# A change to a kernel

A Trainium2 kernel in Tile for eight cores. Each change is traced through the code before it is run; then its result is given, and at the end why.

## The inputs

From the reference program:

~~~python
D_MODEL = 1024
BATCH = 1
SEQ = 512
DEPTH = 2
CHUNK = 64
PLE_DIM = 256
NORM_EPS = 1e-6
N_EVEN = (DEPTH + 1) // 2
N_ODD = DEPTH // 2
A_HEADS = 8
A_HEAD_DIM = 64
A_KV_DIM = 64
A_WIDTH = A_HEADS * A_HEAD_DIM
IDX_HEADS = 4
IDX_DIM = 64
TOPK_MAX = 256
B_HEADS = 8
B_HEAD_DIM = 64
B_WIDTH = B_HEADS * B_HEAD_DIM
DECAY_LORA = 64
AAA_LORA = 64
GATE_LORA = 128
RWKV_GN_EPS = 64e-5
A_COLS = (A_WIDTH, A_KV_DIM, A_KV_DIM, IDX_HEADS * IDX_DIM, IDX_DIM, IDX_HEADS)
B_COLS = (B_WIDTH, B_WIDTH, B_WIDTH, DECAY_LORA, AAA_LORA, GATE_LORA)
A_TOTAL = sum(A_COLS)
B_TOTAL = sum(B_COLS)
MIX_WIDTH = A_WIDTH + B_WIDTH
C_INNER = 2 * D_MODEL
C_HEADS = 4
C_HEAD_DIM = C_INNER // C_HEADS
C_CONV = 4
C_QKV_BLOCK = 4
C_GN_EPS = 1e-5
FFN_HIDDEN = -(-(8 * D_MODEL) // (3 * 256)) * 256
kernel_name = "hybrid_dsa_rwkv7_mlstm_trunk"
~~~

The reference program's inputs, by name, type and shape, before any split over the cores:

~~~text
x: bfloat16 [1, 512, 1024]
p: bfloat16 [2, 1, 512, 256]
mix_norm: bfloat16 [2, 1024]
a_q_gain: bfloat16 [1, 64]
a_k_gain: bfloat16 [1, 64]
w_in_e: bfloat16 [1, 1024, 2756]
b_mu: bfloat16 [1, 1792]
b_w0: bfloat16 [1, 512]
b_w2: bfloat16 [1, 64, 512]
b_a0: bfloat16 [1, 512]
b_a2: bfloat16 [1, 64, 512]
b_g2: bfloat16 [1, 128, 512]
b_k_k: bfloat16 [1, 512]
b_k_a: bfloat16 [1, 512]
b_r_k: bfloat16 [1, 8, 64]
b_gn_g: bfloat16 [1, 512]
b_gn_b: bfloat16 [1, 512]
w_out_e: bfloat16 [1, 1024, 1024]
c_w_up: bfloat16 [1, 1024, 4096]
c_conv_w: bfloat16 [1, 4, 1, 2048]
c_conv_b: bfloat16 [1, 2048]
c_wq: bfloat16 [1, 512, 4, 4]
c_wk: bfloat16 [1, 512, 4, 4]
c_wv: bfloat16 [1, 512, 4, 4]
c_w_if: bfloat16 [1, 6144, 8]
c_b_i: bfloat16 [1, 4]
c_b_f: bfloat16 [1, 4]
c_mh_g: bfloat16 [1, 2048]
c_skip: bfloat16 [1, 2048]
c_w_down: bfloat16 [1, 2048, 1024]
ffn_norm: bfloat16 [2, 1024]
ffn_w_gate: bfloat16 [2, 1024, 2816]
ffn_w_up: bfloat16 [2, 1024, 2816]
ffn_w_down: bfloat16 [2, 2816, 1024]
ple_w: bfloat16 [2, 256, 1024]
ple_norm: bfloat16 [2, 1024]
ple_w_gate: bfloat16 [2, 1024, 1024]
~~~

## The kernel

This version passes the check below. Parts that the changes do not touch are left out, as marked.

~~~python
import math
from contextlib import ExitStack
import ml_dtypes
import numpy as np
import concourse.bass as bass
from concourse import mybir
F32 = mybir.dt.float32
FR = mybir.dt.float32r
BF = mybir.dt.bfloat16
AF = mybir.ActivationFunctionType
OP = mybir.AluOpType
GROUPS = [list(range(8))]
ALL = ("core_a", "core_b", "hbm")
T = 512
NEG = -1.0e30
LN2 = math.log(2.0)
DEC = math.exp(-0.5)
def input_shard_spec():
    return {
        "ffn_w_gate": (None, None, ALL),
        "ffn_w_up": (None, None, ALL),
        "ffn_w_down": (None, ALL, None),
# ... lines 23 to 40 left out
def _consts():
    j = np.arange(128)[:, None]
    t = np.arange(128)[None, :]
    same = (j // 64) == (t // 64)
    m = [same & (j < t), same & (j <= t)]
    for lv in range(6):
        s = 1 << lv
        m.append((j // (2 * s) == t // (2 * s)) & (j // s % 2 == 0) & (t // s % 2 == 1))
    m.append(m[2].T)
    m.append(same)
    f = np.stack([np.asarray(a, np.float32) for a in m], 1).astype(ml_dtypes.bfloat16)
    return f
def kernel(tc, ins, outs):
    nc = tc.nc
    with ExitStack() as es:
        _body(nc, tc, ins, outs, es)
def _body(nc, tc, ins, outs, es):
    V, S, G, PE, SP = nc.vector, nc.scalar, nc.gpsimd, nc.tensor, nc.sync
# ... lines 59 to 64 left out
    def sb(shape, dt, name):
        n = -(-int(np.prod(shape[1:])) * (2 if dt == BF else 4) // 32) * 32
        for i, (o, sz_) in enumerate(holes):
            if sz_ >= n:
                break
        holes[i] = (o + n, sz_ - n)
        live[name] = (o, n)
        return arena.tile(shape, dt, name=name, tag=name, offset=o)
# ... lines 73 to 85 left out
    def tmp(shape, dt, tag, bufs=2):
        return cpool.tile(shape, dt, name=tag, tag=tag, bufs=bufs)
    H = T // 2
# ... lines 89 to 91 left out
    def pt(shape=(128, 512), dt=F32):
        seq[0] += 1
        tg = tags[seq[0] % len(tags)]
        return ps.tile(list(shape), dt, name="psb", tag=tg, bufs=nbank[tg])
    def pbt(shape, dt):
        return ps.tile(shape, dt, name="psb", tag="pb", bufs=nbank["pb"])
    def mm(out, lhsT, rhs, start=True, stop=True, **k):
        return PE.matmul(out, lhsT, rhs, start=start, stop=stop, **k)
    TABLED = (AF.Ln, AF.Exp, AF.Sigmoid, AF.Tanh, AF.Silu)
    tab = [None, []]
    def act(out, in_, f, **k):
        if f in TABLED and tab[0] is not None:
            with tc.issue_after(tab[0]):
                i = S.activation(out, in_, f, **k)
        else:
            i = S.activation(out, in_, f, **k)
        if f in TABLED:
            tab[1].append(i.ins)
        return i
    def table(name):
        with ExitStack() as st_:
            for i in tab[1]:
                st_.enter_context(tc.issue_after(i))
            tab[0] = S.preload_act_table_set(name).ins
        tab[1] = [tab[0]]
    LNEXP = "natural_log_exp_and_others"
    def tt(out, a, b, op, e=V):
        return e.tensor_tensor(out, a, b, op)
    def ts(out, a, s1, s2, op0, op1=None, e=V):
        if op1 is None:
            return e.tensor_scalar(out, a, s1, None, op0)
        return e.tensor_scalar(out, a, s1, s2, op0, op1)
    def stt(out, a, s, b, op0, op1, **k):
        return V.scalar_tensor_tensor(out, a, s, b, op0, op1, **k)
    pid = SP.partition_id()
# ... lines 127 to 140 left out
    for b in range(4):
        SP.dma_start(out=xn[:, b, :], in_=xv[:, b, :])
    idb, onb, trib = cb[:, 0], cb[:, 1], cb[:, 2]
    vr = sb([32, 128], BF, "vr")
    G.memset(vr[:], 0.0)
    vr1 = sb([32, 128], BF, "vr1")
    G.memset(vr1[:], 0.0)
    def row(r, ap, n=128, c0=0, k=1, e=G):
        e.dma_start(out=vr[r : r + k, c0 : c0 + n], in_=ap)
    def row1(r, ap, k=1):
        SP.dma_start(out=vr1[r - 25 : r - 25 + k, :], in_=ap)
    mu = ins["b_mu"]
    mus = mu[:, 0:1536].rearrange("o (k h c) -> h o k c", k=3, c=64)
    G.dma_start(out=vr[13:14, :].rearrange("o (k c) -> o k c", c=64), in_=mus[pg, :, 0:2])
# ... lines 155 to 159 left out
    def wload(out, in_, nrow=1):
        SP.dma_start(out=out, in_=in_)
        for _ in range(nrow):
            if rows:
                row(*rows.pop(0), e=SP)
# ... lines 165 to 191 left out
        G.dma_start(out=xo[b * 16 : b * 16 + 16, :], in_=xr[pg, b])
    cf = _consts()
    NCST = cf.shape[1]
# ... lines 195 to 211 left out
    for b in range(4):
        for c in range(8):
            for h in range(2):
                cm[c, h, b, :, max(0, min(256, 64 * (2 * b + c // 4 + 1) - 256 * h)) :] = NEG
    cms = sb([128, 256], F32, "cms")
    SP.dma_start(out=cms[:], in_=nc.inline_tensor(cm.reshape(8, 128, 256), "cst_cm")[bass.ds(pid, 1)].rearrange("o p n -> (o p) n"))
    xc_ = sb([128, 4, 128], BF, "xcols")
    SP.dma_start(out=xc_[:], in_=xv[:, :, bass.ds(pid * 128, 128)])
    G.dma_start(out=vr1[24:25, :], in_=ins["mix_norm"].rearrange("l (r p) -> l r p", p=128)[1:2, pg])
    G.dma_start(out=vr1[25:27, :], in_=ins["ffn_norm"][:])
    G.dma_start(out=vr1[27:29, :], in_=ins["ple_norm"][:])
# ... lines 223 to 229 left out
    def vec(i, n=128, p0=0):
        return vt[p0 : p0 + n, i : i + 1]
# ... lines 232 to 234 left out
    for b in range(4):
        if b < 2:
            act(sqt[:], xn[:, b, :], AF.Square, accum_out=ssc[:, b : b + 1])
        else:
            stt(sqt2[:], xn[:, b, :], 1.0, xn[:, b, :], OP.mult, OP.mult, accum_out=ssc[:, b : b + 1])
    xh = sb([128, 8, T], BF, "xh")
    xl = sb([128, 8, T], BF, "xl")
    for k in range(8):
# ... lines 243 to 245 left out
        act(xh[:, k, :], p_[:], AF.Copy, scale=vec(k))
        stt(xl[:, k, :], p_[:], vec(k), xh[:, k, :], OP.mult, OP.subtract)
    vt_ps2 = pt((128, 32), BF)
    PE.transpose(vt_ps2[:], vr[:], idb[0:32, 0:32])
    V.tensor_copy(vt[:, 13:25], vt_ps2[:, 13:25])
    omu = sb([128, 4], F32, "omu")
    ts(omu[:], vt[:, 13:17], -1.0, 1.0, OP.mult, OP.add)
    epsb = sb([128, 7], F32, "epsb")
    for i, v_ in enumerate((1e-6, 15.0 * LN2, 64e-5, 1e-5, 0.0, 1.0, math.log(1e-5))):
        V.memset(epsb[:, i : i + 1], v_)
    def eps(i, n=128):
        return epsb[0:n, i : i + 1]
    def rsq(out, in_, n, scale, ei):
        l_ = tmp([128, T], F32, "lnt")
        act(l_[0:n, :], in_, AF.Ln, scale=scale, bias=eps(ei, n))
        act(out, l_[0:n, :], AF.Exp, scale=-0.5)
# ... lines 262 to 267 left out
    def proj(w, lo=True, n=128):
        p_ = pt()
        for k in range(8):
            mm(p_[0:n, :], w[:, k, 0:n], xh[:, k, :], start=(k == 0), stop=(k == 7 and not lo))
            if lo:
                mm(p_[0:n, :], w[:, k, 0:n], xl[:, k, :], start=False, stop=(k == 7))
        return p_
# ... lines 275 to 289 left out
    G.memset(ones256[:], 1.0)
    msk = sb([128, 256], BF, "msk")
    G.memset(m8[:, 0:1], 3.0e38)
    G.memset(rb[:, 128:129], 3.0e38)
# ... lines 294 to 300 left out
    def shifted(w, mi, n, name):
        p_ = proj(w, lo=False)
        u = sb([128, T + 1], F32, name + "_u")
        V.memset(u[:, 0:1], 0.0)
        tt(u[:, 1:], p_[:], r0[:], OP.mult)
        o = sb([128, T], F32, name + "_t")
        act(o[0:n, :], u[0:n, 1:], AF.Copy, scale=omu[0:n, mi : mi + 1])
        return u, o
    def shift_out(out, u, o, a, b, mi):
        stt(out, u[a:b, 0:T], vt[a:b, 13 + mi : 14 + mi], o[a:b, :], OP.mult, OP.add)
    u3, o3 = shifted(wrk, 0, 128, "rk")
    u4, o4 = shifted(wvw, 1, 128, "vw")
# ... lines 313 to 352 left out
    rsq(rqk[:], sp_[:], 128, 1.0 / 64, 0)
    stt(qn[:], qk[0:64, :], vec(24, 64), rqk[0:64, :], OP.mult, OP.mult)
    stt(kn[:], qk[64:128, :], vec(24, 64, 64), rqk[64:128, :], OP.mult, OP.mult)
    tags[:] = ["pa"]
    cs = sb([64, T], F32, "cs")
    V.tensor_tensor_scan(cs[:], rst[:], sg[:], 0.0, OP.mult, OP.add)
    csx = sb([64, T], F32, "csx")
    tt(csx[:], cs[:], sg[:], OP.subtract, e=G)
    ein = sb([64, T], F32, "ein")
    eex = sb([64, T], F32, "eex")
# ... lines 363 to 367 left out
    kkr = sb([64, T], F32, "kkr")
    ts(kkr[:], kk_[:], vec(19, 64), None, OP.mult, e=G)
    sqr = sb([64, T], FR, "sqr")
    act(sqr[:], kkr[:], AF.Square)
    ssr = pt((64, T))
    mm(ssr[:], onr[0:64, 0:64], sqr[:])
    lnr = sb([64, T], F32, "lnr")
    ts(lnr[:], ssr[:], 1e-24, None, OP.max)
    act(lnr[:], lnr[:], AF.Ln, scale=float(2.0**30))
    rn = sb([64, T], F32, "rn")
# ... lines 378 to 383 left out
    kp = sb([64, T], F32, "kp")
    ts(kp[:], av[:], 1.0, vec(20, 64), OP.subtract, OP.mult)
    stt(kp[:], kp[:], 1.0, kk_[:], OP.add, OP.mult)
    rt = sb([64, T], FR, "rt")
    kt = sb([64, T], FR, "kt")
# ... lines 389 to 394 left out
    bn = sb([64, T], FR, "bn")
    stt(bn[:], rr[:], vec(21, 64), kp[:], OP.mult, OP.mult)
    bsp = pt((64, T))
    mm(bsp[:], onr[0:64, 0:64], bn[:])
# ... lines 399 to 403 left out
    pgn = sb([64, T], F32, "pgn")
    ts(pgn[:], gg[:], vec(22, 64), None, OP.mult, e=G)
    ts(bon[:], bon[:], vec(23, 64), None, OP.add, e=G)
    qgn = bon
    tt(qgn[:], qgn[:], gg[:], OP.mult, e=G)
# ... lines 409 to 414 left out
    V.tensor_copy(xoh[:], xof[:])
    tt(xol[:], xof[:], xoh[:], OP.subtract)
    xrp = pt((128, T), BF)
    for b in range(4):
# ... lines 419 to 436 left out
    for h in range(4):
# ... lines 438 to 442 left out
        act(rl[:], lp[:], AF.Relu)
        stt(score[:], rl[:], iw[:, h : h + 1], cms[:] if h == 0 else score[:], OP.mult, OP.add)
    free("xh", "xl", "wa", "wqk", "wik2", "wrk", "wvw", "wav", "wg", "r0", "xo", "xof", "xoh", "xol")
    fg, fu, fd, pw, pgw, pn = [], [], [], [], [], []
    def load_ffn(l, first=True, second=True):
        if first:
            load_gu(l)
        if second:
            load_rest(l)
    def load_gu(l):
        a = sb([128, 8, 352], BF, f"fg{l}")
        SP.dma_start(out=a[:], in_=ins["ffn_w_gate"][l].rearrange("(k p) n -> p k n", p=128))
        fg.append(a)
        a = sb([128, 8, 352], BF, f"fu{l}")
        SP.dma_start(out=a[:], in_=ins["ffn_w_up"][l].rearrange("(k p) n -> p k n", p=128))
        fu.append(a)
# ... lines 459 to 471 left out
    def load_p(l):
        a = sb([128, 4, 256], BF, f"pn{l}")
        SP.dma_start(out=a[:], in_=ins["p"][l, 0].rearrange("(b p) n -> p b n", p=128))
        pn.append(a)
# ... lines 476 to 517 left out
    def tok(src, name):
        p_ = pt((128, 4, 64))
        for p in range(4):
            mm(p_[:, p, :], src[0:64, p * 128 : (p + 1) * 128], idr[0:64, 0:64])
        o = sb([128, 4, 64], FR, name)
        act(o[:], p_[:], AF.Copy)
        return o
# ... lines 525 to 539 left out
    def gram(l, r):
        p_ = pt((128, 4, 128))
        for p in range(4):
            mm(p_[:, p, :], l[:, p * 128 : (p + 1) * 128], r[:, p * 128 : (p + 1) * 128])
        return p_
    def bc(m):
        return m.unsqueeze(1).to_broadcast([128, 4, 128])
# ... lines 547 to 558 left out
    def bc2(m):
        return m.unsqueeze(1).to_broadcast([128, 2, 128])
    for q in range(2):
        tt(DTq[0][q][:], g_abt[:, 2 * q : 2 * q + 2, :], bc2(mlev[0]), OP.mult)
        tt(DTq[0][q][:], bc2(idf), DTq[0][q][:], OP.subtract)
        tt(Dq[0][q][:], g_ab[:, 2 * q : 2 * q + 2, :], bc2(mlev0t), OP.mult)
        tt(Dq[0][q][:], bc2(idf), Dq[0][q][:], OP.subtract)
    tt(aoff[0][:], abt[:], bc(mlev[1]), OP.mult, e=G)
    akt = sb([128, 4, 128], FR, "akt")
    mbt = sb([128, 4, 128], FR, "mbt")
    mkt = sb([128, 4, 128], FR, "mkt")
    g_ = gram(kh, kt)
    act(akt[:], g_[:], AF.Copy)
    g_ = gram(bt, rt)
    act(mbt[:], g_[:], AF.Copy)
    g_ = gram(kh, rt)
    act(mkt[:], g_[:], AF.Copy)
    tt(aoff[1][:], abt[:], bc(mlev[2]), OP.mult, e=G)
    tt(akt[:], akt[:], bc(mU), OP.mult, e=G)
# ... lines 578 to 594 left out
    def flat(a):
        return a[:].rearrange("p a b -> p (a b)")
# ... lines 597 to 629 left out
    for it in range(16):
        src = score if it == 0 else sc2
        V.max(m8[:, 1 + it * 8 : 9 + it * 8], src[:])
        if it < 15:
            V.match_replace(sc2[:], m8[:, 1 + it * 8 : 9 + it * 8], src[:], -3.0e38)
# ... lines 635 to 639 left out
    thr = tk[:, 0:1]
    stt(cum[:, 0:128], m8[:, 1:129], thr, onf, OP.is_gt, OP.mult, accum_out=tk[:, 1:2])
    stt(eq[:], score[:], thr, ones256[:], OP.is_equal, OP.mult, accum_out=tk[:, 2:3])
    V.tensor_copy(tk[0:64, 3:4], tk[64:128, 1:2])
    ts(tk[0:64, 4:5], tk[0:64, 1:2], -1.0, 128.0, OP.mult, OP.add)
    tt(tk[0:64, 4:5], tk[0:64, 4:5], tk[0:64, 3:4], OP.subtract)
    tt(tk[64:128, 4:5], tk[0:64, 4:5], tk[0:64, 2:3], OP.subtract)
    V.tensor_tensor_scan(cum[:], ones256[:], eq[:], 0.0, OP.mult, OP.add)
    stt(cum[:], cum[:], tk[:, 4:5], eq[:], OP.is_gt, OP.mult)
    stt(cum[:], score[:], thr, cum[:], OP.is_lt, OP.add)
    stt(msk[:], cum[:], NEG, cms[:], OP.mult, OP.min)
    with tc.collective(replica_groups=GROUPS, shared_outs=[mall[:]], sems=1) as cc:
        n_ = 0
        for c2 in range(2):
            n_ += cc.remote_dma_broadcast_einops(
                mall[:, :, c2 * 256 : (c2 + 1) * 256], msk[c2 * 64 : c2 * 64 + 64, :], remote_sem=cc.sems[0],
                repeat="R (b p) f -> S (R p) b f", sizes={"b": 4, "p": 16})
        cc.wait_inc(cc.sems[0], n_, acquire=[mall[:]])
    free("score", "m8", "sc2", "rb", "tk", "eq", "cum", "ones256", "ikT", "cms", "msk", "iqT", "cst", "vr", "gr0", "w2", "a2", "g2")
    cnt = [0]
    nsend = [0]
    for i in range(8):
        sb([128, 8, H], BF, f"bg{i}")
    def big(slot, shape=None):
        cnt[0] += 1
        nm = f"bgx{cnt[0]}"
        return arena.tile(shape or [128, 8, H], BF, name=nm, tag=nm, offset=live[f"bg{slot}"][0])
    def hs(a, hf):
        return a[..., hf * H : (hf + 1) * H]
    def pair(f):
        return [f(), f()]
    def ssgt():
        return tmp([8, H], FR, "ssg", 6)
    def sigm(src, n, b=None):
        s_ = tmp([128, H], F32, "si", 3)
        if b is None:
            ts(s_[0:n, :], src, -44.0, None, OP.max)
        else:
            ts(s_[0:n, :], src, b, -44.0, OP.add, OP.max)
        act(s_[0:n, :], s_[0:n, :], AF.Exp, scale=-1.0)
        act(s_[0:n, :], s_[0:n, :], AF.Ln, bias=eps(5, n))
        act(s_[0:n, :], s_[0:n, :], AF.Exp, scale=-1.0)
        return s_
# ... lines 683 to 696 left out
    def a2a_sum(cc, sem, n_, rcv):
        cc.wait_inc(sem, n_, acquire=[rcv[:]])
        acc = pt((128, H))
        for r in range(8):
            mm(acc[:], idb, rcv[:, r, :], start=(r == 0), stop=(r == 7))
        return acc
    def resid(t, x, gx, gi, gnext, first=False):
# ... lines 704 to 706 left out
        if first:
            lasti[0] = tt(x_[:], t, x, OP.add).ins
            act(sq[:], x_[:], AF.Square)
            stt(xs[:], t, vec(gi), gx, OP.mult, OP.add)
        else:
            stt(xs[:], t, vec(gi), gx, OP.mult, OP.add)
            lasti[0] = tt(x_[:], t, x, OP.add).ins
            act(sq[:], x_[:], AF.Square)
        gx_ = scaled(x_, gnext) if gnext is not None else None
        return x_, gx_, xs, sq
    def scaled(x_, gi):
        g_ = tmp([128, H], F32, "gx", 4)
        act(g_[:], x_[:], AF.Copy, scale=vec(gi))
        return g_
    def xsend(cc, sem, xg, xs):
        return cc.remote_dma_broadcast_einops(xg[:], xs[:], remote_sem=sem, repeat="R p f -> S p R f")
    def sqsend(cc, sem, ssg, sq):
        sp3 = pt((1, H))
        mm(sp3[:], onb[:, 0:1], sq[:])
        ssl = tmp([1, H], FR, "ssl")
        act(ssl[:], sp3[:], AF.Copy)
        return cc.remote_dma_broadcast_einops(ssg[:], ssl[:], remote_sem=sem, repeat="R p f -> S (R p) f")
    def rstd(cc, sem, n_, ssg):
        cc.wait_inc(sem, n_, acquire=[ssg[:]])
        sb_ = pt((128, H))
        mm(sb_[:], onr[0:8, :], ssg[:])
        r_ = tmp([128, H], F32, "rg", 4)
        l_ = tmp([128, H], F32, "lnh")
        act(l_[:], sb_[:], AF.Ln, scale=1.0 / 1024, bias=eps(0))
        act(r_[:], l_[:], AF.Exp, scale=-0.5)
        return r_
    def rstd_p(cc, sem, n_, ssg):
        cc.wait_inc(sem, n_, acquire=[ssg[:]])
        t_ = pt((128, 2))
        for b in range(2):
            mm(t_[:, b : b + 1], ssg[:, b * 128 : (b + 1) * 128].bitcast(F32), l1["onm"][:, 0:1])
        w_ = tmp([128, 2], F32, "rw_")
        ts(w_[:], t_[:], 1e-6, None, OP.add)
        tt(w_[:], w_[:], l1["nh"][:].to_broadcast([128, 2]), OP.pow, e=G)
        return w_
    def rstd_q(w_):
        t_ = pt((128, H))
        for b in range(2):
            mm(t_[:, b * 128 : (b + 1) * 128], w_[:, b : b + 1].to_broadcast([128, 128]), idf)
        r_ = tmp([128, H], F32, "rg", 4)
        act(r_[:], t_[:], AF.Copy)
        return r_
    lasti = [None]
    def layer(l, mixl, x, last, fill, mid, nxt=None, extra=()):
        rm, xg = [big(0), big(1)], [big(2), big(3)]
        rf, xp = rm, xg
        ssg, ssp_ = pair(ssgt), pair(ssgt)
        if last:
            xo_, so = [big(8 + i, [128, 2, 8, 128]) for i in range(2)], []
        else:
            xo_, so = [big(4), big(5)], pair(ssgt)
        gx = [scaled(x[hf], 50 + l) for hf in range(2)]
        h = [tmp([128, 3, H], BF, "hff") for _ in range(2)]
        szs = (128, 128, 96)
        x1, g1, xs1, sq1, n1, r1 = ([None] * 2 for _ in range(6))
        x2, g2, sq2, n2, r2, x3, n3, q3, nf, ep_, zs = ([None] * 2 for _ in range(11))
        gpu = {}
        with tc.collective(replica_groups=GROUPS, sems=14 if last else 18,
                           shared_outs=[a[:] for a in (*rm, *xg, *ssg, *ssp_, *xo_, *so, *extra)]) as cc:
            m_ = cc.sems
            def sum_m(hf):
                acc = a2a_sum(cc, m_[hf], nm[hf], rm[hf])
                x1[hf], g1[hf], xs, sq1[hf] = resid(acc[:], x[hf][:], gx[hf][:], 50 + l, 52 + l)
                n1[hf] = xsend(cc, m_[2 + hf], xg[hf], xs)
            def sq_m(hf):
                n1[hf] = (n1[hf], sqsend(cc, m_[4 + hf], ssg[hf], sq1[hf]))
            def r_m(hf):
                r1[hf] = rstd(cc, m_[4 + hf], n1[hf][1], ssg[hf])
            def half_gu(hf, i, w):
                n = szs[i]
                p_ = pt((128, H))
                for k in range(8):
                    mm(p_[0:n, :], w[l][:, k, i * 128 : i * 128 + n], xg[hf][:, k, :], start=(k == 0), stop=(k == 7))
                gpu[hf, i, w is fu] = p_
            def h_gu(hf, i):
                n, r_ = szs[i], r1[hf]
                gt = tmp([128, H], F32, "gt")
                tt(gt[0:n, :], gpu[hf, i, False][0:n, :], r_[0:n, :], OP.mult)
                s_ = sigm(gt[0:n, :], n)
                q_ = tmp([128, H], F32, "qf")
                tt(q_[0:n, :], gpu[hf, i, True][0:n, :], r_[0:n, :], OP.mult)
                tt(q_[0:n, :], q_[0:n, :], gt[0:n, :], OP.mult)
                tt(h[hf][0:n, i, :], q_[0:n, :], s_[0:n, :], OP.mult)
            def gu(hf, i):
                half_gu(hf, i, fg)
                half_gu(hf, i, fu)
                h_gu(hf, i)
            def down(hf, mid=None):
                nf[hf] = a2a_send(cc, m_[6 + hf], rf[hf], [
                    (lambda j, i=i, n=n: fd[l][0:n, i, j * 128 : (j + 1) * 128], h[hf][0:n, i, :])
                    for i, n in enumerate(szs)], mid)
            def sum_f(hf):
                acc = a2a_sum(cc, m_[6 + hf], nf[hf], rf[hf])
                x2[hf], g2[hf], xs, sq2[hf] = resid(acc[:], x1[hf][:], g1[hf][:], 52 + l, None if last else 49, True)
                n2[hf] = xsend(cc, m_[8 + hf], xp[hf], xs)
            def sq_f(hf):
                n3[hf] = sqsend(cc, m_[10 + hf], ssp_[hf], sq2[hf])
            def ple_e(hf):
                ep_[hf] = ep = pt((128, H))
                for k in range(2):
                    mm(ep[:], pw[l][:, k, :], hs(pT_all[l][:, k, :], hf), start=(k == 0), stop=(k == 1))
            def ple_z(hf):
                cc.wait_inc(m_[8 + hf], n2[hf], acquire=[xp[hf][:]])
                zp = pt((128, H))
                for k in range(8):
                    mm(zp[:], pgw[l][:, k, :], xp[hf][:, k, :], start=(k == 0), stop=(k == 7))
                zs[hf] = zp
            def ple_r(hf):
                r2[hf] = rstd(cc, m_[10 + hf], n3[hf], ssp_[hf])
            def ple_s(hf):
                zt = tmp([128, H], F32, "zt")
                tt(zt[:], zs[hf][:], r2[hf][:], OP.mult)
                zs[hf] = zt, sigm(zt[:], 128)
            def ple(hf):
                zt, s_ = zs[hf]
                tt(zt[:], ep_[hf][:], s_[:], OP.mult)
                if last:
                    xb = tmp([128, H], BF, "xs")
                    tt(xb[:], zt[:], x2[hf][:], OP.add)
                    r2[hf] = xb
                else:
                    x3[hf], _, xs, q3[hf] = resid(zt[:], x2[hf][:], g2[hf][:], 49, None)
                    n3[hf] = xsend(cc, m_[12 + hf], xo_[hf], xs)
            def out(hf):
                if last:
                    xfp = pt((128, 2, 128), BF)
                    for b in range(2):
                        PE.transpose(xfp[:, b, :], r2[hf][:, b * 128 : (b + 1) * 128], idb)
                    xfb = tmp([128, 2, 128], BF, "xfb")
                    V.tensor_copy(xfb[:], xfp[:])
                    n3[hf] = cc.remote_dma_broadcast_einops(xo_[hf][:], xfb[:], remote_sem=m_[12 + hf],
                                                            repeat="R p b d -> S p b R d")
                else:
                    q3[hf] = sqsend(cc, m_[14 + hf], so[hf], q3[hf])
            nm = [a2a_send(cc, m_[0], rm[0], mixl(0), None, last)]
            mid(lambda: sum_m(0))
            if last:
                nm.append(a2a_send(cc, m_[1], rm[1], mixl(1)))
                sum_m(0)
                sq_m(0)
                sum_m(1)
            else:
                sq_m(0)
                nm.append(a2a_send(cc, m_[1], rm[1], mixl(1)))
            cc.wait_inc(m_[2], n1[0][0], acquire=[xg[0][:]])
            half_gu(0, 0, fg)
            if last:
                sq_m(1)
            r_m(0)
            half_gu(0, 0, fu)
            if not last:
                sum_m(1)
            h_gu(0, 0)
            half_gu(0, 1, fg)
            if not last:
                sq_m(1)
            half_gu(0, 1, fu)
            h_gu(0, 1)
            cc.wait_inc(m_[3], n1[1][0], acquire=[xg[1][:]])
            gu(0, 2)
            r_m(1)
            gu(1, 0)
            down(0)
            gu(1, 1)
            gu(1, 2)
            sum_f(0)
            down(1, lambda: sq_f(0))
            ple_z(0)
            ple_r(0)
            ple_s(0)
            fill()
            sum_f(1)
            ple_e(0)
            with tc.issue_after(lasti[0]):
                ple(0)
            sq_f(1)
            ple_z(1)
            out(0)
            ple_e(1)
            ple_r(1)
            def ple_end():
                ple_s(1)
                ple(1)
            def recv_x(hf):
                cc.wait_inc(m_[12 + hf], n3[hf], acquire=[xo_[hf][:]])
                return xo_[hf]
            def recv_r(hf):
                return (rstd, rstd_p)[hf](cc, m_[14 + hf], q3[hf], so[hf])
            if last:
                ple_end()
                recv_x(0)
                out(1)
                recv_x(1)
            else:
                nxt(cc, m_, recv_x, recv_r, ple_end, lambda: out(1))
        return xo_ if last else x3
    xr2 = []
    for hf in range(2):
        x_ = tmp([128, H], F32, "xres", 6)
        G.tensor_copy(x_[:], hs(xres[:], hf))
        xr2.append(x_)
    l1 = {"xg": [None] * 2, "r": [None] * 2, "fps": [None] * 2}
    gall = [tmp([64, H], FR, "gall") for _ in range(2)]
    def l1_in(cc, m_, recv_x, recv_r, ple_end, out1):
        tags[:] = MIXED
        free("fg0", "fu0", "fd0", "pw0", "pgw0", "ppT0", "wo", "xres0", "mix0", "mix1")
        xm, wgs = l1["xm"], l1["wgs"]
        onm = l1["onm"] = sb([8, 1], F32, "onm")
        nh = l1["nh"] = sb([128, 1], F32, "nh")
        G.memset(nh[:], -0.5)
        G.memset(onm[:], 1.0 / 1024)
        xcv = l1["xcv"] = [sb([128, 4, H], BF, f"xcv{q}") for q in range(2)]
        qT = l1["qT"] = [sb([128, 4, H], BF, f"qT{q}") for q in range(2)]
        kT = l1["kT"] = [sb([128, 4, H], BF, f"kT{q}") for q in range(2)]
        vtm = l1["vtm"] = [sb([128, T], BF, f"vtm{q}") for q in range(4)]
        onv = l1["onv"] = sb([128, 128], BF, "onv")
        G.memset(onv[:], 1.0 / 512)
        on5 = l1["on5"] = sb([128, H], F32, "on5")
        G.memset(on5[:], 1.0)
        vb = sb([128, 4], F32, "vb")
        vbs = l1["vbs"] = sb([128, 4], BF, "vbs")
        l1["gz"] = [sb([128, 2, H], F32, f"gz{q}") for q in range(2)]
        l1["sxz"] = [sb([128, 2, H], F32, f"sxz{q}") for q in range(2)]
        xg, r_, gn, fps = l1["xg"], l1["r"], [None] * 2, l1["fps"]
        def in_mm(hf, i):
            p_ = pt((128, H))
            for k in range(8):
                mm(p_[:], wxm[:, k, i * 128 : (i + 1) * 128], xg[hf][:, k, :], start=(k == 0), stop=(k == 7))
            return p_
        def in_w(hf, i, p_):
            tt(xm[:, i, 3 + hf * H : 3 + (hf + 1) * H], p_[:], r_[hf][:], OP.mult)
        def in_x(hf, i):
            in_w(hf, i, in_mm(hf, i))
        def in_c(hf, i):
            c_ = pt((128, H))
            for tap in range(4):
                mm(c_[:], diag[:, tap, i, :], xm[:, i, tap + hf * H : tap + (hf + 1) * H], start=(tap == 0), stop=(tap == 3))
            act(xcv[hf][:, i, :], c_[:], AF.Silu, bias=vec(25 + i))
        def gates(hf):
            gtp = pt((8, H))
            for i in range(2):
                mm(gtp[:], wgs[:, 1, i, :], xm[:, i, 3 + hf * H : 3 + (hf + 1) * H], start=(i == 0), stop=False)
            for i in range(2):
                mm(gtp[:], wgs[:, 0, i, :], xcv[hf][:, i, :], start=False, stop=(i == 1))
            gts = sb([8, H], FR, f"gts{hf}")
            V.tensor_copy(gts[:], gtp[:])
            gn[hf] = cc.remote_dma_broadcast_einops(gall[hf][:], gts[:], remote_sem=m_[16 + hf], repeat="R p f -> S (R p) f")
        def qk1(hf, i):
            p_ = pt((128, H))
            mm(p_[:], bw[:, 0, i, :], xcv[hf][:, i, :])
            act(qT[hf][:, i, :], p_[:], AF.Copy)
            p_ = pt((128, H))
            mm(p_[:], bw[:, 1, i, :], xcv[hf][:, i, :])
            ts(kT[hf][:, i, :], p_[:], 512.0**-0.5, None, OP.mult)
        def vv(hf):
            for s in (2 * hf, 2 * hf + 1):
                p_ = pt((128, 4, 128))
                for i in range(4):
                    mm(p_[:, i, :], xm[:, i, 3 + s * 128 : 3 + (s + 1) * 128], bw[:, 2, i, :])
                act(vtm[s][:], p_[:].rearrange("p a b -> p (a b)"), AF.Copy, accum_out=vb[:, s : s + 1])
                ts(vbs[:, s : s + 1], vb[:, s : s + 1], 1.0 / 512, None, OP.mult, e=G)
        def selg(hf):
            cc.wait_inc(m_[16 + hf], gn[hf], acquire=[gall[hf][:]])
            ip, fp = pt((128, H)), pt((128, H))
            mm(fp[:], sels[:, 1, :], gall[hf][:])
            mm(ip[:], sels[:, 0, :], gall[hf][:])
            fps[hf] = ip, fp
        xg[0] = recv_x(0)
        ps_ = [in_mm(0, 0)]
        ple_end()
        r_[0] = recv_r(0)
        table("silu_and_others")
        ps_.append(in_mm(0, 1))
        ps_.append(in_mm(0, 2))
        out1()
        in_w(0, 0, ps_[0])
        in_w(0, 1, ps_[1])
        ps_.append(in_mm(0, 3))
        in_c(0, 0)
        in_w(0, 2, ps_[2])
        in_c(0, 1)
        in_w(0, 3, ps_[3])
        zz(0, 0)
        in_c(0, 2)
        zz(0, 1)
        in_c(0, 3)
        xg[1] = recv_x(1)
        ps_ = [in_mm(1, 0)]
        w1 = recv_r(1)
        gates(0)
        ps_.append(in_mm(1, 1))
        r_[1] = rstd_q(w1)
        in_w(1, 0, ps_[0])
        ps_.append(in_mm(1, 2))
        in_w(1, 1, ps_[1])
        in_c(1, 0)
        ps_.append(in_mm(1, 3))
        in_w(1, 2, ps_[2])
        in_c(1, 1)
        in_w(1, 3, ps_[3])
        zz(1, 0)
        in_c(1, 2)
        zz(1, 1)
        in_c(1, 3)
        table(LNEXP)
        gates(1)
        selg(0)
        chain_f1(0)
        for i in range(4):
            qk1(0, i)
        chain_f2(0)
        for i in range(2):
            qk1(1, i)
        selg(1)
        chain_f1(1)
        for i in range(2, 4):
            qk1(1, i)
        vv(0)
        vv(1)
        free("wxm", "diag", "bw", "gts0", "gts1")
    def zz(hf, i):
        p_ = pt((128, H))
        for k in range(8):
            mm(p_[:], wz[:, k, i * 128 : (i + 1) * 128], l1["xg"][hf][:, k, :], start=(k == 0), stop=(k == 7))
        zt = tmp([128, H], F32, "gt")
        tt(zt[:], p_[:], l1["r"][hf][:], OP.mult)
        act(l1["gz"][hf][:, i, :], zt[:], AF.Silu)
    def sxz(hf, i):
        stt(l1["sxz"][hf][:, i, :], l1["xcv"][hf][:, i, :], vec(47 + i), l1["gz"][hf][:, i, :], OP.mult, OP.mult)
    def row_(name, hf):
        t = l1[name, hf] = sb([128, H], F32, f"{name}{hf}")
        return t
    def chain_f1(hf):
        ip, fp = l1["fps"][hf]
        fa, mn = row_("fa", hf), row_("mn", hf)
        act(fa[:], fp[:], AF.Abs, bias=bifs[:, 1:2])
        ts(mn[:], fp[:], bifs[:, 1:2], 0.0, OP.add, OP.min)
        act(fa[:], fa[:], AF.Exp, scale=-1.0)
        act(fa[:], fa[:], AF.Ln, bias=eps(5))
        ib = row_("ib", hf)
        ts(ib[:], ip[:], bifs[:, 0:1], None, OP.add)
    def chain_f2(hf):
        fa, mn, ib = (l1[n, hf] for n in ("fa", "mn", "ib"))
        tt(mn[:], mn[:], fa[:], OP.subtract)
        F_, M_ = row_("F_", hf), row_("M_", hf)
        V.tensor_tensor_scan(F_[:], l1["on5"][:], mn[:], 0.0 if hf == 0 else l1["F_", 0][:, H - 1 : H], OP.mult, OP.add)
        tt(ib[:], ib[:], F_[:], OP.subtract)
        V.tensor_tensor_scan(M_[:], l1["on5"][:], ib[:], 0.0 if hf == 0 else l1["M_", 0][:, H - 1 : H], OP.mult, OP.max)
        em = row_("em", hf)
        tt(em[:], F_[:], M_[:], OP.add, e=G)
        act(em[:], em[:], AF.Exp, scale=-2.0, bias=eps(6))
    def gcols(hf):
        ib = l1["ib", hf]
        gtr = pt((128, 2))
        for s in range(2):
            mm(gtr[:, s : s + 1], ib[0:1, s * 128 : (s + 1) * 128], onf[0:1, 0:1])
        gc_ = l1["gcol", hf] = tmp([128, 2], F32, "gcol")
        V.tensor_copy(gc_[:], gtr[:])
    def t0_(hf, s):
        return max(0, s * 128 - hf * H)
    def pm_q(hf):
        l1["qk", hf] = []
        for s in range(2 * hf + 2):
            t0 = t0_(hf, s)
            p_ = pt((128, H))
            for i in range(4):
                mm(p_[:, t0:], l1["kT"][s // 2][:, i, (s % 2) * 128 : (s % 2) * 128 + 128], l1["qT"][hf][:, i, t0:], start=(i == 0), stop=(i == 3))
            l1["qk", hf].append(p_)
    def pm_w(hf):
        M_ = l1["M_", hf]
        Pm = l1["Pm", hf] = []
        for s in range(2 * hf + 2):
            t0, g_ = t0_(hf, s), l1["gcol", s // 2][:, s % 2 : s % 2 + 1]
            ee = sb([128, H], F32, f"ee{hf}{s}")
            if s < 2 * hf:
                act(ee[:], M_[:], AF.Exp, scale=-1.0, bias=g_)
            else:
                ts(ee[:, t0:], M_[:, t0:], g_, 0.0, OP.subtract, OP.max)
                act(ee[:, t0:], ee[:, t0:], AF.Exp, scale=-1.0)
                tt(ee[:, t0 : t0 + 128], ee[:, t0 : t0 + 128], trib, OP.mult, e=G)
            o = sb([128, H], BF, f"Pm{hf}{s}")
            tt(o[:, t0:], l1["qk", hf][s][:, t0:], ee[:, t0:], OP.mult)
            Pm.append(o)
    def over_s(hf, lhs):
        p_ = pt((128, H))
        n = 2 * hf + 2
        for s in range(n):
            t0 = t0_(hf, s)
            mm(p_[:, t0:], lhs(s), l1["Pm", hf][s][:, t0:], start=(s == 0), stop=(s == n - 1))
        return p_
    def num(hf, mid=None):
        mup = over_s(hf, lambda s: l1["vbs"][:, s : s + 1].to_broadcast([128, 128]))
        mu_, vr_ = row_("mu_", hf), row_("vr_", hf)
        act(mu_[:], mup[:], AF.Copy)
        act(vr_[:], mup[:], AF.Square)
        dp = over_s(hf, lambda s: onb)
        n2 = row_("n2", hf)
        act(n2[:], dp[:], AF.Square)
        nsq = l1["nsq", hf] = []
        yg = l1["yg", hf] = [sb([128, H], F32, f"yg{hf}{i}") for i in range(2)]
        stt(n2[:], n2[:], 1e-5, l1["em", hf][:], OP.mult, OP.max)
        for i in range(4):
            if i == 2 and mid is not None:
                mid()
            p_ = over_s(hf, lambda s: l1["vtm"][s][:, i * 128 : (i + 1) * 128])
            o = sb([128, H], BF, f"nsq{hf}{i}")
            act(o[:], p_[:], AF.Square)
            nsq.append(o)
            if i < 2:
                tt(yg[i][:], p_[:], mu_[:], OP.subtract)
                tt(yg[i][:], yg[i][:], l1["gz"][hf][:, i, :], OP.mult, e=G)
    def fin(hf):
        vr_, n2, nsq = l1["vr_", hf], l1["n2", hf], l1["nsq", hf]
        e2p = pt((128, H))
        for i in range(4):
            mm(e2p[:], l1["onv"][:], nsq[i][:], start=(i == 0), stop=(i == 3))
        tt(vr_[:], e2p[:], vr_[:], OP.subtract)
        stt(vr_[:], vr_[:], 0.0, n2[:], OP.max, OP.add)
        l_ = tmp([128, H], F32, "lnh")
        act(l_[:], vr_[:], AF.Ln)
        act(vr_[:], l_[:], AF.Exp, scale=-0.5)
    def fin_y(hf):
        vr_, yg = l1["vr_", hf], l1["yg", hf]
        for i in range(2):
            sxz(hf, i)
        for i in range(2):
            stt(yg[i][:], yg[i][:], vec(45 + i), vr_[:], OP.mult, OP.mult)
            tt(yo[hf][:, i, :], yg[i][:], l1["sxz"][hf][:, i, :], OP.add)
    pT_all = []
    def ppt(l):
        o = sb([128, 2, T], BF, f"ppT{l}")
        for k in range(2):
            p_ = pt((128, T), BF)
            for b in range(4):
                PE.transpose(p_[:, b * 128 : (b + 1) * 128], pn[l][:, b, k * 128 : (k + 1) * 128], idb)
            act(o[:, k, :], p_[:], AF.Copy)
        pT_all.append(o)
        if l == 0:
            free("pn0")
            load_p(1)
    def fill0():
        for tap in range(4):
            for i in range(4):
                ts(diag[:, tap, i, :], idb, vec(29 + tap * 4 + i), None, OP.mult)
        l1["wgs"] = gate_weights()
        ppt(0)
    def gate_weights():
        wgp = pt((128, 2, 2, 8))
        bwt = sb([128, 3, 2, 128], BF, "bwt")
        for a in range(3):
            p_ = pt((128, 2, 128), BF)
            for i in range(2):
                PE.transpose(p_[:, i, :], bw[:, a, i, :], idb)
            act(bwt[:, a], p_[:], AF.Copy)
        for i in range(2):
            mm(wgp[:, 0, i, :], bwt[:, 0, i, :], wif[:, 0, i, :], stop=False)
            mm(wgp[:, 0, i, :], bwt[:, 1, i, :], wif[:, 1, i, :], start=False)
            mm(wgp[:, 1, i, :], bwt[:, 2, i, :], wif[:, 2, i, :])
        wgs = sb([128, 2, 2, 8], BF, "wgs")
        act(wgs[:], wgp[:], AF.Copy)
        free("bwt", "wqc")
        return wgs
    PEONLY = {mybir.EngineType.PE}
    AD = {mybir.EngineType.Activation, mybir.EngineType.DVE}
    rw = sb([64, T], FR, "rw")
    mtc = sb([64, 8, 64], FR, "mtc")
    gc = sb([64, 8, 64], FR, "gc")
    pc = ein[:].rearrange("k (p c t) -> k c p t", c=2, t=64)[:, :, :, 63:64]
    st = sb([64, 8, 64], FR, "st")
    zb = sb([64, 64], FR, "zb")
    G.memset(zb[:].bitcast(F32), 0.0)
    mixh = [sb([128, H], BF, f"mix{hf}") for hf in range(2)]
    pTh = [sb([128, 2, H], BF, "pT0"), sb([128, 4, H], BF, "pT1")]
    yTh = [sb([64, H], FR, f"yT{hf}") for hf in range(2)]
    ych = [sb([64, H], F32, f"yc{hf}") for hf in range(2)]
    ysqh = [sb([64, H], FR, f"ysq{hf}") for hf in range(2)]
    yrsh = [sb([64, H], F32, f"yrs{hf}") for hf in range(2)]
    mps, vps, lps, mxs, sms, pes = {}, {}, {}, {}, {}, {}
    def chain(c):
        sp2 = pt((64, 64))
        mm(sp2[:], mtc[:, c, :], st[:, c - 1, :] if c > 1 else gc[:, 0, :])
        stt(st[:, c, :], sp2[:], ein[:, c * 64 + 63 : c * 64 + 64], gc[:, c, :], OP.mult, OP.add)
    def ypart(hf):
        yp = pt((64, H))
        mm(yp[:], zb[:], hs(rt[:], hf), stop=False, skip_group_check=True)
        for p in range(2):
            ysl = yp[:, p * 128 : (p + 1) * 128]
            mm(ysl, vtk[:, 2 * hf + p, :], mkt[:, 2 * hf + p, :], start=False, stop=False, skip_group_check=True)
            mm(ysl, wun[:, 2 * hf + p, 64:128], mbt[:, 2 * hf + p, :], start=False, stop=False, skip_group_check=True)
        for c in range(1 if hf == 0 else 4, 4 + 4 * hf):
            c0 = (c - 4 * hf) * 64
            mm(yp[:, c0 : c0 + 64], st[:, c - 1, :] if c > 1 else gc[:, 0, :], rw[:, c * 64 : (c + 1) * 64], start=False,
               stop=(c == 3 + 4 * hf), skip_group_check=True)
        act(yTh[hf][:], yp[:], AF.Copy)
    def ymean(hf):
        mps[hf] = pt((64, H))
        mm(mps[hf][:], onr[0:64, 0:64], yTh[hf][:])
        stt(ych[hf][:], mps[hf][:], -1.0 / 64, yTh[hf][:], OP.mult, OP.add)
        act(ysqh[hf][:], ych[hf][:], AF.Square)
    def yvar(hf):
        vps[hf] = pt((64, H))
        mm(vps[hf][:], onr[0:64, 0:64], ysqh[hf][:])
        tt(ych[hf][:], ych[hf][:], hs(pgn[:], hf), OP.mult, e=G)
        l_ = tmp([128, H], F32, "lnh")
        act(l_[0:64, :], vps[hf][:], AF.Ln, scale=1.0 / 64, bias=eps(2, 64))
        act(yrsh[hf][:], l_[0:64, :], AF.Exp, scale=-0.5)
    def yout(hf):
        tt(ych[hf][:], ych[hf][:], yrsh[hf][:], OP.mult)
        tt(mixh[hf][64:128, :], ych[hf][:], hs(qgn[:], hf), OP.add)
    def inb(f, *a):
        old = tags[:]
        tags[:] = ["pb"]
        r = f(*a)
        tags[:] = old
        return r
    def qkm(b):
        w_ = 128 * (b + 1)
        lps[b] = lp = inb(pt)
        mm(lp[:, 0:w_], qn[:, b * 128 : (b + 1) * 128], kn[:, 0:w_], stop=False)
        mm(lp[:, 0:w_], idb, mall[:, b, 0:w_], start=False)
    def sexp(b):
        w_ = 128 * (b + 1)
        mx = mxs[b] = tmp([128, 2], F32, "mx")
        V.reduce_max(mx[:, 0:1], lps[b][:, 0:w_], axis=mybir.AxisListType.X)
        ts(mx[:, 1:2], mx[:, 0:1], -0.125, None, OP.mult)
        pe_ = pes[b] = tmp([128, T], BF, "pe_")
        sm = sms[b] = tmp([128, 2], F32, "sm")
        act(pe_[:, 0:w_], lps[b][:, 0:w_], AF.Exp, scale=0.125, bias=mx[:, 1:2], accum_out=sm[:, 0:1])
    pns = {}
    def snorm(b):
        w_, sm = 128 * (b + 1), sms[b]
        V.reciprocal(sm[:, 1:2], sm[:, 0:1])
        pns[b] = pnn = tmp([128, T], BF, "pnn")
        ts(pnn[:, 0:w_], pes[b][:, 0:w_], sm[:, 1:2], None, OP.mult)
    def strans(b):
        tp = inb(pt, (128, 4, 128), BF)
        for i in range(b + 1):
            PE.transpose(tp[:, i, :], pns[b][:, i * 128 : (i + 1) * 128], idb)
        c0 = (b % 2) * 128
        act(pTh[b // 2][:, 0 : b + 1, c0 : c0 + 128], tp[:, 0 : b + 1, :], AF.Copy)
    def attn(hf):
        op_ = inb(pt, (64, H))
        n = 2 + 2 * hf
        for i in range(n):
            c0 = 128 * (i == n - 1)
            mm(op_[:, c0:], vat[:, i, :], pTh[hf][:, i, c0:], start=(i == 0), stop=(i == n - 1))
        act(mixh[hf][0:64, :], op_[:], AF.Copy)
    def mix_first():
        tags[:] = ["pa"]
        for h in range(2):
            h0 = 64 * h
            mtp = pt((64, 4, 64))
            gcp = pt((64, 4, 64))
            mm(mtp[:].rearrange("k p j -> k (p j)"), idr[h0 : h0 + 64, h0 : h0 + 64], idr4[h0 : h0 + 64].rearrange("k p j -> k (p j)"), stop=False, skip_group_check=True)
            for p in range(4):
                mm(mtp[:, p, :], wun[h0 : h0 + 64, p, 0:64], btk[h0 : h0 + 64, p, :], start=False, stop=(p == 3), skip_group_check=True)
            act(mtc[:].rearrange("k (p c) j -> k c p j", c=2)[:, h], mtp[:], AF.Copy)
            for p in range(4):
                mm(gcp[:, p, :], khk[h0 : h0 + 64, p, :], vtk[h0 : h0 + 64, p, :], stop=False)
                mm(gcp[:, p, :], btk[h0 : h0 + 64, p, :], wun[h0 : h0 + 64, p, 64:128], start=False)
            tt(gc[:].rearrange("k (p c) j -> k c p j", c=2)[:, h], gcp[:], pc[:, h].to_broadcast([64, 4, 64]), OP.mult)
        rwp = inb(pt, (64, T))
        mm(rwp[:], idr[0:64, 0:64], rt[:], stop=False, skip_group_check=True)
        for p in range(4):
            mm(rwp[:, p * 128 : (p + 1) * 128], wun[:, p, 0:64], mbt[:, p, :], start=False, stop=(p == 3), skip_group_check=True)
        act(rw[:], rwp[:], AF.Copy)
        chain(1)
        qkm(0)
        chain(2)
        ypart(0)
        sexp(0)
        qkm(1)
        chain(3)
        ymean(0)
        sexp(1)
        chain(4)
        yvar(0)
        snorm(0)
        chain(5)
        strans(0)
# ... lines 1292 to 1317 left out
    MIXED = ["pa", "pb", "pa", "pa", "pb", "pa", "pb", "pa"]
# ... lines 1319 to 1326 left out
    def c_second(sum_first):
        fin_y(1)
# ... lines 1329 to 1345 left out
~~~

## The check

Each version is built for the chip and then run in the instruction-level simulator with its race detector on. The run must end, and the outputs must be finite and agree with the reference within bounds. A version can fail by a data race, a semaphore race, a deadlock, NaN or inf, wrong values, a read of memory that it has not written, or a refusal by the build. The simulator fills memory that was never written with NaN and refuses most reads of bytes that still belong to an earlier tile. Tile gives a tile its slot at its first write; tiles of one tag take their slots in the order in which the code first writes them, while other ready work may be reordered; a deadlock over slots is found when the kernel is built.

## Change 1, to the kernel above

~~~diff
--- before.py
+++ after.py
@@ -928,6 +928,9 @@
         G.memset(onv[:], 1.0 / 512)
         on5 = l1["on5"] = sb([128, H], F32, "on5")
         G.memset(on5[:], 1.0)
+        msk = l1["msk"] = sb([128, H], F32, "msk")
+        G.memset(msk[:, 128:], 0.0)
+        ts(msk[:, 0:128], trib, -200.0, 200.0, OP.mult, OP.add, e=G)
         vb = sb([128, 4], F32, "vb")
         vbs = l1["vbs"] = sb([128, 4], BF, "vbs")
         l1["gz"] = [sb([128, 2, H], F32, f"gz{q}") for q in range(2)]
@@ -1086,9 +1089,8 @@
             if s < 2 * hf:
                 act(ee[:], M_[:], AF.Exp, scale=-1.0, bias=g_)
             else:
-                ts(ee[:, t0:], M_[:, t0:], g_, 0.0, OP.subtract, OP.max)
+                stt(ee[:, t0:], M_[:, t0:], g_, l1["msk"][:, 0 : H - t0], OP.subtract, OP.max)
                 act(ee[:, t0:], ee[:, t0:], AF.Exp, scale=-1.0)
-                tt(ee[:, t0 : t0 + 128], ee[:, t0 : t0 + 128], trib, OP.mult, e=G)
             o = sb([128, H], BF, f"Pm{hf}{s}")
             tt(o[:, t0:], l1["qk", hf][s][:, t0:], ee[:, t0:], OP.mult)
             Pm.append(o)
~~~

### Trace

1. Hunks.
 - Hunk 1, in `l1_in`: a new arena buffer `msk`, [128, 256] F32, 1024 bytes per partition, stored as `l1["msk"]`. Columns 128: are set by a GpSimd memset, and columns 0:128 by a GpSimd `tensor_scalar` reading `trib`.
 - Hunk 2, in `pm_w`, diagonal branch: the VectorE `ts` becomes `stt` with `l1["msk"][:, 0 : H - t0]` as second tensor. The GpSimd multiply by `trib` is removed. No semaphore, PSUM bank or collective changes.

2. Who writes msk before its first read? `G.memset(msk[:, 128:], 0.0)` writes columns 128..255 and the `ts` writes 0..127, so all 256 columns on 128 partitions are filled. `pm_w` reads them through `l1["msk"]`. It needs `l1["gcol", ...]`, `l1["qk", hf]` and `M_`; `M_` comes from `chain_f2`, called inside `l1_in` well after the new lines. The two GpSimd writes are disjoint and neither reads the other, so the Q7 cores' lack of mutual order does not matter. The VectorE read is a tracked access of the same tile, so a semaphore orders it.

3. Values. `trib` is a 0/1 bf16 mask, the one the removed line multiplied by. For 1: 1*(-200)+200 = 0. For 0: 200. Both are exact in F32. The new first step is max(M - g, msk). Where the mask is 1 this is max(M - g, 0), the old expression. Where it is 0 the result is at least 200, and exp(-200) is about 1.4e-87, below the smallest F32 subnormal, so it becomes 0. The old path got 0 by multiplication. The later product with the finite `qk` gives 0 in both.

4. Do the slices meet the triangle? With H = 256:
 - hf=0, s=0: t0 = 0, msk 0:256; the triangle covers ee columns 0..127, zeros cover 128..255.
 - hf=0, s=1: t0 = 128, msk 0:128 against `M_[:, 128:]`, width 128.
 - hf=1, s=0 and 1: s < 2, the other branch, unchanged.
 - hf=1, s=2: t0 = 0, width 256. s=3: t0 = 128, width 128.
 The removed multiply covered `t0 : t0 + 128`, which is msk 0:128 each time. Widths agree.

5. Operands. `stt` passes (M_, g_, msk) with ops subtract then max, so M - g comes first. `g_` is a [128, 1] F32 column, and all tensors start at partition 0 in SBUF, so the two-quadrant VectorE hazard does not arise. The Trainium skill warns that a VectorE instruction with two SBUF inputs contends with GpSimd reads; that costs time only. The GpSimd `tensor_scalar` has SBUF operands only and touches no PSUM.

6. Removed GpSimd step: what ordered ee afterwards? The next reader is `tt(o[:, t0:], ..., ee[:, t0:], OP.mult)` on VectorE. It now depends on the ScalarE Exp of the same tile, also tracked. No manual wait belonged to the removed line.

7. The name. An earlier `msk` (bf16, 512 bytes) is broadcast to `mall`, then appears in `free(..., "msk", ...)`. The new `sb` sets `live["msk"]` again. Its tag repeats with another shape and offset (shape here in bytes per partition: 1024 against 512). Could it return the old bytes? `sb` passes an explicit `offset=o`, and the old tile's last access, the broadcast, is far earlier in the program, so its release cannot depend on the new write. Inside `l1_in`, `msk` is a local name and disturbs no closure. `free` and the arena's creation are left out.

8. Space. `sb` has no failure branch visible: without a fitting hole it takes the last. Growth is 1024 bytes. Just before, `free("fg0", "fu0", "fd0", ...)` returns two [128, 8, 352] bf16 buffers alone worth 11264 bytes, beside others. Later first-fit placements shift, but the hole list and arena total are left out, so no sum can be formed. Printed lines show no overflow.

9. Slot waiting. The new tile's bytes come from holes already freed, so the accesses it must follow precede it in program order. That leaves no cycle through GpSimd; `ple_end`, `out1` and the receives come after but do not feed those earlier accessors.

10. Forecast. No fault was followed to a failure. The riskiest new access is the VectorE read of `l1["msk"][:, 0 : H - t0]`, closed by the memset and `ts` that together fill it and by the matching widths of step 4. Residual doubt lies with the repeated tag and unseen arena space. A pass is expected.

Verdict before the run: it passes the check (chance of passing: 82 in 100).

### Result

The version was refused by the build.

~~~text
AssertionError: In a pool, same tags must have the same bufs, align_bytes and offset, but bufs 1 != 1 or align_bytes 32 != 32 or offset 20992 != 68384 for msk
~~~

## Trying a fix

Step 7 noticed that the tag `msk` repeats with another offset, but asked only about old bytes. The message refuses exactly that repeat: offset 20992 against 68384 for `msk`, while bufs (1 and 1) and align_bytes (32 and 32) agree. The new buffer needs a name of its own.

~~~diff
--- before.py
+++ after.py
@@ -929,5 +929,5 @@
         on5 = l1["on5"] = sb([128, H], F32, "on5")
         G.memset(on5[:], 1.0)
-        msk = l1["msk"] = sb([128, H], F32, "msk")
+        msk = l1["msk"] = sb([128, H], F32, "dmsk")
         G.memset(msk[:, 128:], 0.0)
         ts(msk[:, 0:128], trib, -200.0, 200.0, OP.mult, OP.add, e=G)
~~~

`sb` uses its name as the tag, and no printed line uses `dmsk`, so the pool sees one offset for it. The dictionary key `l1["msk"]` and the reader in `pm_w` stay as they are. The 1024 bytes still shift later first-fit placements, and the left-out hole list could hide a lack of space or a name clash. The values and widths of the mask hold, so a pass is likely. Chance of passing: 83 in 100.

The patched version passed the check.

The build now accepts the tag, and the simulator run passes with the whole change in place, though not on a chip. The patch cures the fault for the check and gives up nothing: the mask, its key `l1["msk"]` and the read in `pm_w` stay. Giving the earlier bf16 `msk` another string, in its `sb` and in its `free`, should serve too by the same rule, but was not run. No hunk was run alone.

## Why change 1 failed

The build states the rule: within one pool, tiles of one tag must have the same bufs, align_bytes and offset. `sb` passes its name as `tag=name` and a hole's start as `offset=o`, so one string used twice meets the rule only if both calls land on the same offset. Before the change, the string `msk` appeared in one printed `sb` call. `free(..., "msk", ...)` did not release the tag from its offset.

On a chip. The build refuses this version, so no program exists and nothing reaches a chip.

The trace in hindsight. Step 7 reached the place and closed it wrongly. After noting "Its tag repeats with another shape and offset" it asked only whether old bytes could come back, and took "`sb` passes an explicit `offset=o`" as reassurance, although that offset is what the build compares.

The printed code pointed the other way. `big` avoids a repeat: `nm = f"bgx{cnt[0]}"` gives a fresh name to each tile that it places at an offset already in use. The per-layer and per-half names `f"fg{l}"` and `f"xcv{q}"` show the same habit. A repeated tag with an offset from a different hole was thus something to carry to the build's own checks.

Step 10 listed "the repeated tag" as a residual doubt, yet forecast a pass. Step 8's statement that no sum can be formed stands, and the patched version's pass shows that the buffer fits. The slice widths of step 4 hold on recount. Step 2 says that `chain_f2` is called inside `l1_in`; the printed `l1_in` calls only `chain_f2(0)`, and the call for half 1 is not printed, but it reads what `chain_f1(1)` makes there, so it too comes after the new lines.

To carry over. When a change adds a buffer through a helper that uses the name as the pool tag and picks an offset, search the whole kernel for that name, freed buffers included: a second tile of that tag in the same pool with another offset, bufs or align_bytes is refused.
